# A change to a kernel

A Trainium2 kernel in raw Bass. Each change is traced through the code before it is run; then its result is given, and at the end why.

## The inputs

From the reference program:

~~~python
D_MODEL = 1024
BATCH = 1
SEQ = 512
DEPTH = 4
CHUNK = 64
N_META = 16
N_MIXERS = 3
N_POOL_LAYERS = (DEPTH + 2) // 3
N_DIFF_LAYERS = (DEPTH + 1) // 3
N_CONV_LAYERS = DEPTH // 3
POOL_WINDOWS = (2, 4, 8, 16)
POOL_GROUP = D_MODEL // len(POOL_WINDOWS)
DA_HEADS = 8
DA_HEAD_DIM = D_MODEL // (2 * DA_HEADS)
Q_BLOCK = 128
REL_BUCKETS = 32
REL_MAX_DIST = 128
CONV_WIDTH = 31
FFN_HIDDEN = ((8 * D_MODEL + 3 * 256 - 1) // (3 * 256)) * 256
RMS_EPS = 1e-6
LN_EPS = 1e-5
SUBLN_EPS = 1e-5
kernel_name = 'hybrid_pool_diffattn_conformer_trunk'
_drawn_inputs = setup_inputs
def setup_inputs(seed: int = 0) -> dict:
    key = jax.random.key(seed)
    ks = jax.random.split(key, 32)
    D, F = D_MODEL, FFN_HIDDEN
    return {
        'x': _normal(ks[0], (BATCH, SEQ, D), 1.0),
        'meta_tokens': _normal(ks[1], (N_META, D), 1.0),
        'norm_mix_g': 1.0 + _normal(ks[2], (DEPTH, D), 0.05),
        'norm_ffn_g': 1.0 + _normal(ks[3], (DEPTH, D), 0.05),
        'final_norm_g': 1.0 + _normal(ks[4], (D,), 0.05),
        'rel_bias_table': _normal(ks[5], (REL_BUCKETS, DA_HEADS), 0.5),
        'pool_w': _normal(ks[6], (N_POOL_LAYERS, len(POOL_WINDOWS), POOL_GROUP, POOL_GROUP), POOL_GROUP ** -0.5),
        'pool_b': _normal(ks[7], (N_POOL_LAYERS, D), 0.02),
        'pool_scale': 0.5 + _normal(ks[8], (N_POOL_LAYERS, D), 0.05),
        'attn_w_qkv': _normal(ks[9], (N_DIFF_LAYERS, D, 3 * D), D ** -0.5),
        'attn_w_o': _normal(ks[10], (N_DIFF_LAYERS, D, D), D ** -0.5),
        'attn_lambda_q1': _normal(ks[11], (N_DIFF_LAYERS, DA_HEAD_DIM), 0.1),
        'attn_lambda_k1': _normal(ks[12], (N_DIFF_LAYERS, DA_HEAD_DIM), 0.1),
        'attn_lambda_q2': _normal(ks[13], (N_DIFF_LAYERS, DA_HEAD_DIM), 0.1),
        'attn_lambda_k2': _normal(ks[14], (N_DIFF_LAYERS, DA_HEAD_DIM), 0.1),
        'attn_subln_g': 1.0 + _normal(ks[15], (N_DIFF_LAYERS, 2 * DA_HEAD_DIM), 0.05),
        'conv_w_in': _normal(ks[16], (N_CONV_LAYERS, D, 2 * D), D ** -0.5),
        'conv_b_in': _normal(ks[17], (N_CONV_LAYERS, 2 * D), 0.02),
        'conv_dw_w': _normal(ks[18], (N_CONV_LAYERS, CONV_WIDTH, D), CONV_WIDTH ** -0.5),
        'conv_dw_b': _normal(ks[19], (N_CONV_LAYERS, D), 0.02),
        'conv_ln_g': 1.0 + _normal(ks[20], (N_CONV_LAYERS, D), 0.05),
        'conv_ln_b': _normal(ks[21], (N_CONV_LAYERS, D), 0.02),
        'conv_w_out': _normal(ks[22], (N_CONV_LAYERS, D, D), D ** -0.5),
        'conv_b_out': _normal(ks[23], (N_CONV_LAYERS, D), 0.02),
        'ffn_w_gate': _normal(ks[24], (DEPTH, D, F), D ** -0.5),
        'ffn_w_up': _normal(ks[25], (DEPTH, D, F), D ** -0.5),
        'ffn_w_down': _normal(ks[26], (DEPTH, F, D), F ** -0.5),
    }
def setup_inputs(seed=0):
    import zlib
    import numpy as np
    out = dict(_drawn_inputs(seed))
    spreads = {}
    factors = {'conv_b_in': 6.062, 'conv_dw_b': 3.624, 'conv_ln_b': 6.416, 'conv_b_out': 4.35}
    for name, (base, spread) in spreads.items():
        noise = np.random.default_rng([zlib.crc32(name.encode()), seed]).standard_normal(out[name].shape)
        drawn = base * np.exp(spread * noise) if base else spread * noise
        out[name] = __import__('jax').numpy.asarray(drawn.astype(out[name].dtype))
    for name, factor in factors.items():
        out[name] = (out[name] * factor).astype(out[name].dtype)
    return out
~~~

## The kernel

This version passes the check below. Parts that the changes do not touch are left out, as marked.

~~~python
import math
from contextlib import ExitStack
import numpy as np
import concourse.bass as bass
from concourse import mybir
F32 = mybir.dt.float32
F32R = mybir.dt.float32r
I32 = mybir.dt.int32
ALU = mybir.AluOpType
ACT = mybir.ActivationFunctionType
ds = bass.ds
P = 128
D = 1024
SEQ = 512
META = 16
TOK = META + SEQ
HALF = TOK // 2
# ... lines 18 to 20 left out
HEADS = 8
HEAD_DIM = 64
# ... lines 23 to 35 left out
TILE_ROWS = (P, P, P, TOK - LAST - OVER - P, LAST)
# ... lines 37 to 42 left out
QT = SEQ // P
# ... lines 44 to 60 left out
LATE_HEADS = 2
# ... lines 62 to 109 left out
            phase(f"down{layer}", [LAST_F * P] * NB)
    first["down3"] = len(cols)
    cols.extend([SLOT] * LAST_F)
    return cols, first
def pairs_done(first, t):
    return FFN_PAIRS * sum(t >= first[f"down{layer}"] for layer in range(4))
class Placer:
    def __init__(self, nc, offset, end):
        self.nc, self.offset, self.end = nc, offset, end
    def __call__(self, name, shape, dt=F32):
        tensor = self.nc.alloc_sbuf_tensor_at(name, shape, dt, offset=self.offset)
        self.offset += -(-4 * int(np.prod(shape[1:])) // 32) * 32
        assert self.offset <= self.end, (name, self.offset - self.end)
        return tensor
class Memory:
    def __init__(self, nc, ctx):
        words = nc.sbuf_bytes_remaining // 4 - 16
        base = -(-nc.sbuf_base // 32) * 32
        end = nc.sbuf_base + 4 * words
        ctx.enter_context(nc.sbuf_tensor("arena", [P, words], F32))
        new = Placer(nc, base, end)
        self.h = new("h", [P, NB * TOK])
        self.y_hi = new("y_hi", [P, NB * TOK], F32R)
        self.y_lo = new("y_lo", [P, NB * TOK], F32R)
        self.w_raw = new("w_raw", [P, SLOTS, SLOT])
        self.w_hi = new("w_hi", [P, SLOTS, SLOT], F32R)
        self.w_lo = new("w_lo", [P, SLOTS, SLOT], F32R)
        self.ident = new("ident", [P, P])
# ... lines 138 to 145 stand in the diff
        self.row_parts = new("row_parts", [P, 2 * QT])
        self.lam_s = new("lam_s", [P, 8])
        self.neg_lam = self.lam_s[:, 4:5]
        self.sub_gain = self.lam_s[:, 5:6]
        self.pool_bs = new("pool_bs", [P, 2, NB])
        keep = new.offset
        new = Placer(nc, keep, end)
        self.z_hi = new("z_hi", [P, TILES, D], F32R)
        z_lo_at = new.offset
        self.z_lo = new("z_lo", [P, TILES, D], F32R)
        self.bands = new("bands", [P, 4, BANDS], F32R)
        self.x_square = new("x_square", [P, NB * TOK])
        self.lam_rows = new("lam_rows", [P, 4, HEAD_DIM])
        self.lam_prod = new("lam_prod", [P, HEAD_DIM])
        self.table = new("table", [HEADS, BUCKETS])
        self.rel = new("rel", [HEADS, REL_PITCH])
        self.vec_rows = new("vec_rows", [ROWS, D])
        self.x_rows = new("x_rows", [P, TILES, D])
        new = Placer(nc, z_lo_at, z_lo_at + 4 * TILES * D)
        self.bands_raw = new("bands_raw", [P, 4, LOW0])
        new = Placer(nc, keep, z_lo_at)
        self.row_squares = new("row_squares", [P, TILES, D])
        new = Placer(nc, keep, end)
        self.hid_hi = new("hid_hi", [P, NB * TOK], F32R)
        self.hid_lo = new("hid_lo", [P, NB * TOK], F32R)
        t_at = new.offset
        self.t_hi = new("t_hi", [P, PRODUCTS, 4, HALF], F32R)
        t_lo_at = new.offset
        self.t_lo = new("t_lo", [P, PRODUCTS, 4, HALF], F32R)
        mix_at = new.offset
# ... lines 176 to 179 left out
        new = Placer(nc, keep + 4 * 4 * TOK, keep + 4 * 8 * TOK)
        self.x_low = new("x_low", [P, 4 * TOK])
        new = Placer(nc, keep + 4 * 12 * TOK, keep + 4 * 16 * TOK)
        self.x_high = new("x_high", [P, 4 * TOK])
        new = Placer(nc, mix_at, end)
        self.gate4 = new("gate4", [P, 4, HALF])
        self.up4 = new("up4", [P, 4, HALF])
        new = Placer(nc, keep, end)
# ... lines 188 to 190 left out
        self.k = new("k", [P, TOK])
        self.v = new("v", [P, TOK])
        self.q_hi = new("q_hi", [P, TOK], F32R)
        self.q_lo = new("q_lo", [P, TOK], F32R)
        self.k_hi = new("k_hi", [P, TOK], F32R)
        self.k_lo = new("k_lo", [P, TOK], F32R)
        self.v_hi = new("v_hi", [P, 5, P], F32R)
        self.v_lo = new("v_lo", [P, 5, P], F32R)
        self.wt_hi = new("wt_hi", [P, QT - 1, QT * P], F32R)
        self.wt_lo = new("wt_lo", [P, QT - 1, QT * P], F32R)
        self.wtm_hi = new("wtm_hi", [META, 5, P], F32R)
        self.wtm_lo = new("wtm_lo", [META, 5, P], F32R)
        self.scores = new("scores", [P, 2, TOK])
        self.weights0 = new("weights0", [P, TOK])
        self.weights1 = new("weights1", [P, TOK])
        self.weights_meta = new("weights_meta", [P, P])
        self.o_raw = new("o_raw", [P, TOK])
        self.o_sq = self.sumsq
        self.o_diag = self.square
        row_maxima = new("row_maxima", [P, 8])
        self.row_max, self.row_max1, self.neg_max = (row_maxima[:, 2 * n:2 * n + 2] for n in range(3))
        row_sums = new("row_sums", [P, 16])
        self.row_sum, self.row_eps = row_sums[:, 0:10], row_sums[:, 10:15]
        self.row_ratio = row_maxima[:, 6:7]
        self.o_x = new("o_x", [P, 5])
# ... lines 216 to 223 stand in the diff
        self.cv_sig = new("cv_sig", [P, TOK])
        self.cv_u = new("cv_u", [P, UPAD + TOK])
        self.cv_odd = new("cv_odd", [P, TOK])
        self.cv = new("cv", [P, NB * TOK])
        self.cv_sum = new("cv_sum", [P, TOK])
        self.cv_mean = new("cv_mean", [P, TOK])
        self.cv_square = new("cv_square", [P, NB * TOK])
        self.u_hi = new("u_hi", [P, 2, UPAD + TOK], F32R)
        self.u_lo = new("u_lo", [P, 2, UPAD + TOK], F32R)
        self.vec_hi = new("vec_hi", [P, NB * ROWS], F32R)
        self.vec_lo = new("vec_lo", [P, NB * ROWS], F32R)
        conv_at = new.offset
        self.cv_hi = new("cv_hi", [P, NB * TOK], F32R)
        self.cv_lo = new("cv_lo", [P, NB * TOK], F32R)
        new = Placer(nc, conv_at, new.offset)
        self.tap_hi = new("tap_hi", [P, 2, TENSOR_TAPS, P], F32R)
        self.tap_lo = new("tap_lo", [P, 2, TENSOR_TAPS, P], F32R)
        new = Placer(nc, t_at, t_lo_at)
        self.out_rows = new("out_rows", [P, QT, D])
        self.gain_rows = new("gain_rows", [P, D])
        self.out_squares = new("out_squares", [P, D])
class Semaphores:
    def __init__(self, sem):
        self.vec_in = sem("vec_in")
        self.lam_in = sem("lam_in")
# ... lines 249 to 300 left out
        self.turned = sem("turned")
# ... lines 302 to 307 left out
        self.o_diagonal = sem("o_diagonal")
# ... lines 309 to 350 left out
def wait(eng, sem, value):
    if not (isinstance(value, int) and value <= 0):
# ... lines 353 to 359 left out
def turn_number(h, what):
    if isinstance(h, int) and h == 1:
        return {"v": 0, "w01": 1, "w2": 2}[what]
    if isinstance(h, int) and h == HEADS + 1:
        return 6 * h - 9 + {"w3": 0, "sums": 1, "o": 2}[what]
    return h * 6 + ({"w3": 0, "v": 1, "sums": 2, "w01": 3, "o": 4, "w2": 5}[what] - 9)
def split_number(h, what):
    if isinstance(h, int) and h == 1:
# ... lines 368 to 374 left out
def trunk(nc, a, out):
# ... lines 376 to 378 left out
    with ctx:
# ... lines 380 to 383 left out
        ps = ctx.enter_context(nc.psum_tensor("ps", [P, 8, 512], F32))
# ... lines 385 to 418 left out
        def _(sp):
# ... lines 420 to 435 left out
            def load(off, i, per, src, at_col, width):
                slot = off % SLOTS
                sp.dma_start(m.w_raw[:, slot, at_col:at_col + width].rearrange("p (k c) -> p k c", k=src.shape[1]),
# ... lines 439 to 463 left out
            def load_ffn(layer):
                wg, wu, wd = (a[name][layer] for name in ("ffn_w_gate", "ffn_w_up", "ffn_w_down"))
                part0, down0 = first[f"part{layer}"], first[f"down{layer}"]
                def load_product_pair(i, q):
                    f0 = HEAD_F + 2 * q
                    for slot, (w, f) in enumerate(((wg, f0 + 1), (wg, f0), (wu, f0 + 1), (wu, f0))):
# ... lines 470 to 474 left out
                def load_part(i, j):
                    for c in range(4):
# ... lines 477 to 480 left out
                        rows = wd[0:4 * P, :] if j == 0 else wd[ds(i * (4 * P) + 4 * j * P, 4 * P), :]
                        load(c, 0, 4, rows[:, c * 2 * P:(c + 1) * 2 * P].rearrange("(k p) c -> p k c", p=P), 0, SLOT)
# ... lines 483 to 501 left out
            for n, name in enumerate(("attn_lambda_q1", "attn_lambda_k1", "attn_lambda_q2", "attn_lambda_k2")):
                sp.dma_start(m.lam_rows[:, n, :], a[name].to_broadcast([P, HEAD_DIM])).then_inc(s.lam_in, 16)
# ... lines 504 to 507 left out
            w = a["attn_w_qkv"][0]
            with sp.Fori(0, HEADS) as i:
                for c, (k0, n, c0) in enumerate(((0, 8, 0), (0, 8, D), (0, 4, 2 * D), (4, 4, 2 * D))):
                    free(t0 + c, i, 4)
                    load(t0 + c, i, 4, columns(w, k0 * P, n * P, i * P + c0), 0, n * P)
            load_out("attn_out", a["attn_w_o"][0], (8,), 4)
            load_ffn(1)
            w = a["conv_w_in"][0]
            load_pairs("conv_in", w[:, 0:D], w[:, D:2 * D], NB)
            load_out("conv_out", a["conv_w_out"][0], (8,), 4)
            load_ffn(2)
            load_pool("pool3", 1)
            load_ffn(3)
            sp.wait_ge(s.products, 2 * PRODUCTS * pair_of(3, FFN_PAIRS))
            sp.dma_start(m.gain_rows[:, :], a["final_norm_g"].rearrange("(o n) -> o n", o=1).to_broadcast([P, D]))\
                .then_inc(s.gain_in, 16)
            for i in range(QT):
                for ready, c in ((s.first_ready, 0), (s.second_ready, SEQ)):
                    sp.wait_ge(ready, i + 1)
                    sp.dma_start(out[0, i * P:(i + 1) * P, c:c + SEQ], m.out_rows[:, i, c:c + SEQ]).then_inc(s.out_done, 16)
            sp.wait_ge(s.out_done, 16 * 2 * QT)
        @block.gpsimd
        def _(pool):
            pool.memset(m.vec_rows[:, :], 0.0).then_inc(s.vec_zeroed, 1)
            pool.memset(m.tok_x[:, :], 1.0).then_inc(s.tok_cleared, 1)
            pool.memset(m.ident[:, :], 0.0)
            pool.memset(m.ones[:, :], 1.0)
            pool.drain()
            pool.affine_select(out=m.ident[:, :], in_=m.ident[:, :], compare_op=ALU.not_equal, fill=1.0, base=0,
                               pattern=[[-1, P]], channel_multiplier=1).then_inc(s.consts_ready, 1)
            pool.memset(m.bands_raw[:, :, :], 0.0)
            pool.drain()
            for g, win in enumerate(WINDOWS):
                for at in (BAND0, FIRST0):
                    pool.memset(m.bands_raw[:, g, at:at + BAND_N], 1.0 / win)
            pool.drain()
            for g, win in enumerate(WINDOWS):
                for t in range(win - 1):
                    pool.memset(m.bands_raw[:, g, FIRST0 + t:FIRST0 + t + 1], 1.0 / (t + 1))
            pool.drain()
            for at in (BAND0, FIRST0):
                t = m.bands_raw[:, :, at:at + BAND_N]
                pool.affine_select(out=t, in_=t, compare_op=ALU.is_ge, fill=0.0, base=0, pattern=[[0, 4], [1, BAND_N]],
                                   channel_multiplier=-1)
            pool.drain()
            for at in (BAND0, FIRST0):
                for g, win in enumerate(WINDOWS):
                    t = m.bands_raw[:, g, at:at + BAND_N]
                    pool.affine_select(out=t, in_=t, compare_op=ALU.is_ge, fill=0.0, base=win - 1, pattern=[[-1, BAND_N]],
                                       channel_multiplier=1)
            pool.drain()
            diagonal = m.ident[:, :].rearrange("p (o c) -> p o c", o=1).to_broadcast([P, 4, P])
            for at in (BAND0, FIRST0):
                t = m.bands_raw[:, :, at:at + P]
                e = pool.tensor_tensor(t, t, diagonal, ALU.subtract)
            e.then_inc(s.band_built, 1)
# ... lines 564 to 567 left out
                    pool.wait_ge(s.h_ready, NB * hn + 1)
                pool.memset(m.sumsq[:, :], 0.0)
                pool.drain()
                with pool.Fori(0, NB) as d:
                    if r in SUMS_OF_SQUARES:
                        pool.wait_ge(s.square_ready, d + (squares_before(r) + 1))
                        square = blk(m.cv_square if r == R_FFN2 else m.x_square, d)
                    else:
                        pool.wait_ge(s.h_ready, d + (NB * hn + 1))
                        pool.tensor_tensor(m.square[:, :], blk(m.h, d), blk(m.h, d), ALU.mult)
                        pool.drain()
                        square = m.square[:, :]
                    pool.tensor_tensor(m.sumsq[:, :], m.sumsq[:, :], square, ALU.add).then_inc(s.sumsq_ready, 1)
                    pool.drain()
            pool.wait_ge(s.table_in, 16)
            pool.memset(m.rel[:, REL_N:], 0.0)
            for i0, n, b in bucket_runs():
                last = pool.tensor_copy(m.rel[:, i0:i0 + n], m.table[:, b:b + 1].to_broadcast([HEADS, n]))
            pool.drain().then_inc(s.rel_ready, 1)
            sum_squares(R_FFN0, H_POOL0)
            sum_squares(R_ATTN, H_FFN0)
            pool.wait_ge(s.tile_used, first["attn"])
            pool.wait_ge(s.rel_out, 16)
            pool.dma_start(m.bias[:, :].rearrange("p (h n) -> p h n", h=HEADS),
                           bass.AP(rel_dram.tensor, -REL0 - BIAS0, [[REL_PITCH - 1, P], [P * REL_PITCH, HEADS], [1, TOK]]))\
# ... lines 593 to 598 stand in the diff
            pool.drain()
            pool.tensor_copy(m.bias_cur[:, :], m.bias[:, 0:TOK]).then_inc(s.bias_cur_ready, 1)
            def row_factors(hd):
                x, r, t, v = m.o_x[:, :], m.o_r[:, :], m.o_t[:, :], m.o_v[:, :]
                pool.wait_ge(s.o_guessed, hd + 1)
                for step in range(2):
                    pool.tensor_tensor(t, r, r, ALU.mult)
                    pool.drain()
                    pool.tensor_tensor(t, t, x, ALU.mult)
                    pool.drain()
                    if step == 0:
                        pool.tensor_scalar(v, t, 0.375, -1.25, ALU.mult, ALU.add)
                        pool.drain()
                        pool.tensor_tensor(t, v, t, ALU.mult)
                        pool.drain()
                        pool.tensor_scalar(t, t, 1.0, 1.875, ALU.mult, ALU.add)
                    else:
                        pool.tensor_scalar(t, t, -0.5, 1.5, ALU.mult, ALU.add)
# ... lines 617 to 626 stand in the diff
                row_factors(hd - 1)
            for hd in range(HEADS - LATE_HEADS + 1, HEADS):
                pool.wait_ge(s.scores_read, hd * 5)
                pool.tensor_copy(m.bias_cur[:, :], m.bias[:, hd * TOK:(hd + 1) * TOK]).then_inc(s.bias_cur_ready, 1)
            sum_squares(R_FFN1, H_ATTN)
            sum_squares(R_CONV, H_FFN1)
            pool.memset(m.cv_sum[:, :], 0.0)
            pool.drain()
            with pool.Fori(0, NB - 1) as d:
                pool.wait_ge(s.cv_ready, d + 1)
                pool.tensor_tensor(m.cv_sum[:, :], m.cv_sum[:, :], blk(m.cv, d), ALU.add).then_inc(s.cv_summed, 1)
                pool.drain()
            sum_squares(R_FFN2, H_CONV)
            pool.wait_ge(s.bands_out, 16)
            pool.wait_ge(s.tile_used, first["down2"] + 1)
            pool.dma_start(m.bands[:, :, :], bands_dram).then_inc(s.bands_in, 16)
            sum_squares(R_POOL3, H_FFN2)
            pool.wait_ge(s.tok_ready, 2)
            for d in range(NB):
                pool.wait_ge(s.y_ready, NB * Y_POOL3 + d + 1)
                pool.tensor_tensor(blk(m.h, d), blk(m.h, d), m.pool_bs[:, 1, d:d + 1].to_broadcast([P, TOK]), ALU.add)\
                    .then_inc(s.h_biased, 1)
            sum_squares(R_FFN3, H_POOL3)
        @block.tensor
        def _(pe):
            def chunk(bank, half, slot, col, x_hi, x_lo, begin, end):
                for w, xs in ((m.w_hi, (x_hi, x_lo)), (m.w_lo, (x_hi,))):
                    for n, x in enumerate(xs):
                        for hf in range(1 if half == SEQ else 2):
                            mm = pe.matmul(ps[:, bank + hf, 0:half], w[:, slot, col:col + P], x(hf),
# ... lines 657 to 660 left out
            def sum_tokens(r, starts=(0, 128, 256, 384, TOK - P), bank=7):
                pe.wait_ge(s.sumsq_ready, NB * (pool_sums(r) + 1))
                for n, t in enumerate(starts):
                    if t + P > TOK:
                        pe.matmul(ps[:, bank, n:n + 1], m.sumsq[:, TOK - P:TOK], m.ones[:, 0:1], start=True, stop=True)
                    rows = min(P, TOK - t)
                    mm = pe.matmul(ps[0:rows, bank, n:n + 1], m.sumsq[:, t:t + rows], m.ones[:, 0:1], start=True,
                                   stop=True)
                mm.then_inc(s.token_sums, 1)
            def sum_squares(r, square, between=None):
                nth = SUMS_OF_PAIRS.index(r)
                for j in range(PAIRS):
# ... lines 673 to 675 left out
                    for n, t in enumerate((0, 128, 256, 384, TOK - P)):
                        mm = pe.matmul(ps[:, 7, n * PAIRS + j:n * PAIRS + j + 1], blk(square, 2 * j, t, P),
                                       m.ones[:, 0:1], start=True, stop=True)
                mm.then_inc(s.token_sums, 1)
            def spread_rstd(r):
                pe.wait_ge(s.diag_ready, spreads(r) + 1)
                for hf in range(2):
                    mm = pe.matmul(ps[:, 6 + hf, 0:HALF], m.ones[:, :], m.square[:, hf * HALF:(hf + 1) * HALF],
                                   start=True, stop=True)
                mm.then_inc(s.rstd_sums, 1)
            def pool_layer(name, which, r, yn, hn):
                t0 = first[name]
                def rows_times_weights(i):
                    base = 2 * (i % 4)
                    rows = TILE_ROWS[i]
# ... lines 691 to 694 left out
                    for g in range(4):
# ... lines 696 to 698 left out
                        out = ps[0:rows, base + g // 2, (g % 2) * 256:(g % 2 + 1) * 256]
                        for k in range(2):
                            at = (2 * g + k) * TOK + TILE_STARTS[i]
                            for n, (y, w) in enumerate(((m.y_hi, m.w_hi), (m.y_lo, m.w_hi), (m.y_hi, m.w_lo))):
                                mm = pe.matmul(out, y[:, at:at + rows], w[:, (t0 + g) % SLOTS, k * 256:(k + 1) * 256],
# ... lines 704 to 720 left out
            def windows(d, which, hn):
# ... lines 722 to 733 left out
                for i, out, c0, c1 in ((1, low, P, CUT), (2, high, 0, WIDE), (3, high, OVER + P - CUT - 1, CUT), (4, high, WIDE - LAST, WIDE)):
                    hi, lo = z_of(i)
                    at = BAND0 + c0 + (CUT if i > 1 else 0) - TILE_STARTS[i]
                    for n, z in enumerate((hi, lo)):
# ... lines 738 to 740 left out
            def convolve(c, par):
                pe.wait_ge(s.taps_ready, c + 1)
                pe.wait_ge(s.u_lo_ready, c + 1)
                for tap in range(TENSOR_TAPS):
                    for n, (w, u) in enumerate(((m.tap_hi, m.u_hi), (m.tap_hi, m.u_lo), (m.tap_lo, m.u_hi))):
# ... lines 746 to 810 left out
            def out_layer(name, hn, x_hi, x_lo, split, per_round, ready, ready0, entry, t0=0, half=HALF):
                tile0 = first[name]
                per = per_round * len(split)
                def round_of(i, head):
                    for g in range(per_round):
# ... lines 816 to 821 left out
                        for c, n in enumerate(split):
# ... lines 823 to 854 left out
            def ffn(layer, r, yn, hn, t0=0, half=HALF, pooled=None):
# ... lines 856 to 861 left out
                def products(i, q, kind):
# ... lines 863 to 866 left out
                    def product(sub, t, bank):
                        for k in range(4):
                            at = sub * SUB + k * P
                            for n, (w, b) in enumerate(((hi, m.t_hi), (hi, m.t_lo), (lo, m.t_hi))):
                                mm = pe.matmul(ps[:, bank, 0:hw], w[:, at:at + P], b[:, t, k, 0:hw],
# ... lines 872 to 950 left out
                def down_rows():
# ... lines 952 to 954 left out
                    def rows_of(i, b, k0, k1):
                        at, c = META + i * P, b * SEQ
                        bank = ps[:, 2 * i + b, :]
                        if k0 == 0:
                            for d in range(4):
                                col = (4 * b + d) * TOK + at
                                pe.matmul(bank[:, d * P:(d + 1) * P], m.h[:, col:col + P], m.ident[:, :], start=d == 0,
                                          stop=False, is_transpose=True)
                        for k in range(k0, k1):
# ... lines 964 to 966 left out
                            for n, (x, w) in enumerate(((x_hi, w_hi), (x_lo, w_hi), (x_hi, w_lo))):
                                mm = pe.matmul(bank, x, w, start=False, stop=k == LAST_F - 1 and n == 2)
# ... lines 969 to 999 left out
            def project(h, par, c, k0, k1):
                head = isinstance(h, int) and h == 0
# ... lines 1002 to 1020 left out
            def score(h, par, j):
                wait(pe, s.scores_read, h * 5 + j)
                q0 = META + j * P if j < QT else 0
                for part, k0, k1 in score_parts(j):
                    col = part * HALF
                    for n, (q, k) in enumerate(((m.q_hi, m.k_hi), (m.q_lo, m.k_hi), (m.q_hi, m.k_lo))):
                        for c in range(2):
                            rows = slice(c * HEAD_DIM, (c + 1) * HEAD_DIM)
                            mm = pe.matmul(ps[:, (4, proj_banks(par, 1))[part] + c, col:col + k1 - k0], q[rows, q0:q0 + P],
                                           k[rows, k0:k1], start=n == 0, stop=n == 2)
                mm.then_inc(s.scores_done, 1)
            def turn_weights(h, tiles_j):
                for n, j in enumerate(tiles_j):
                    w = (m.weights0, m.weights1)[j % 2]
                    pe.wait_ge(s.weights_ready, h * 5 + (j + 1))
                    for i in range(j + 1):
                        col = (i * len(tiles_j) + n) * P
                        pe.transpose(ps[:, 7, col:col + P], w[:, META + i * P:META + (i + 1) * P], m.ident[:, :])
                    mm = pe.transpose(ps[:, 6, n * P:(n + 1) * P], w[:, 0:P], m.ident[:, :])
                return mm
            def weights_times_v(h):
                parts = [(0, META, m.wtm_hi[:, 0:QT, :].rearrange("p j e -> p (j e)"),
                          m.wtm_lo[:, 0:QT, :].rearrange("p j e -> p (j e)"), 0)]
                for i in range(QT):
                    row, cols_i = (i, slice(i * P, QT * P)) if i < QT - 1 else (1, slice(0, P))
                    parts.append((i + 1, P, m.wt_hi[:, row, cols_i], m.wt_lo[:, row, cols_i], i * P))
                for n, (vi, rows, hi, lo, q0) in enumerate(parts):
                    for x, (v, w) in enumerate(((m.v_hi, hi), (m.v_hi, lo), (m.v_lo, hi))):
                        pe.matmul(ps[:, 4, q0:QT * P], v[0:rows, vi, :], w, start=n == 0 and x == 0,
                                  stop=n == QT and x == 2)
                for x, (v, w) in enumerate(((m.v_hi, m.wtm_hi), (m.v_hi, m.wtm_lo), (m.v_lo, m.wtm_hi))):
                    mm = pe.matmul(ps[:, 5, 0:META], v[0:META, 0, :], w[:, QT, 0:META], start=x == 0, stop=x == 2)
                mm.then_inc(s.pv_done, 1)
            def o_sums(h):
                pe.wait_ge(s.o_squares, h + 1)
                for n in range(QT + 1):
                    q0 = META + n * P if n < QT else 0
                    mm = pe.matmul(ps[:, 6, n:n + 1], m.o_sq[:, q0:q0 + P], m.ones[:, 0:1], start=True, stop=True)
# ... lines 1059 to 1064 stand in the diff
            def turn_rows(rows, meta):
                for i, tile in enumerate(rows):
                    pe.transpose(ps[:, 7, i * P:(i + 1) * P], tile, m.ident[:, :])
                pe.transpose(ps[:, 6, 0:P], meta, m.ident[:, :]).then_inc(s.turned, 1)
            def banks67_free(h, what):
                wait(pe, s.turned_lo, turn_number(h, what))
            def attn_out(g, k):
                tile = first["attn_out"] + g
                if k == 0:
                    pe.wait_ge(s.lo_ready, tile + 1)
                    if g == 0:
                        pe.wait_ge(s.qkv_read, 3 * HEADS)
                    elif g == 1:
                        pe.wait_ge(s.scores_read, 5 * HEADS - 1)
                    elif g == 2:
                        pe.wait_ge(s.o_copied, HEADS)
                    elif g == 3:
                        pe.wait_ge(s.o_normed, HEADS)
                    elif g >= 4:
                        pe.wait_ge(s.h_ready, NB * H_ATTN + g - 3)
                pe.wait_ge(s.o_lo_ready, k + 1)
                mm = chunk(2 * (g % 4), HALF, tile % SLOTS, k * P, operand(m.o_hi, k, 0, HALF),
                           operand(m.o_lo, k, 0, HALF), k == 0, k == HEADS - 1)
                if k == HEADS - 1:
                    mm.then_inc(s.tile_used, 1)
            def turn_last_weights(h):
# ... lines 1091 to 1093 left out
                pe.transpose(ps[:, 6, P:2 * P], m.weights_meta[:, :], m.ident[:, :]).then_inc(s.turned, 1)
            def attention_step(h, par, proj, mid, old):
                h1, h2 = h - 1, h - 2
                last = isinstance(h, int) and h == HEADS
# ... lines 1098 to 1110 left out
                if proj and isinstance(h, int) and h == 0:
# ... lines 1112 to 1135 left out
                if proj and isinstance(h, int) and h == 0:
                    spread_rstd(R_ATTN)
                if mid:
                    banks67_free(h, "w01")
                    turn_weights(h1, (0, 1)).then_inc(s.turned, 1)
# ... lines 1141 to 1152 left out
                if mid:
                    banks67_free(h, "w2")
                    turn_weights(h1, (2,)).then_inc(s.turned, 1)
# ... lines 1156 to 1177 left out
            for i, n in enumerate(TILE_ROWS):
# ... lines 1179 to 1181 left out
                for d in range(NB):
                    mm = pe.transpose(ps[:, 2 * (i % 3) + d // 4, (d % 4) * P:(d % 4) * P + n],
                                      m.x_rows[0:n, i, d * P:(d + 1) * P], m.ident[0:n, 0:n])
                mm.then_inc(s.rows_turned, 1)
            pe.wait_ge(s.vec_in, 16 * 12)
            for d in range(NB):
                mm = pe.transpose(ps[:, 7, d * ROWS:(d + 1) * ROWS], m.vec_rows[:, d * P:(d + 1) * P],
                                  m.ident[0:ROWS, 0:ROWS])
# ... lines 1190 to 1206 left out
            for hf in range(2):
                pe.matmul(ps[:, 4 + hf, 0:HALF], m.ones[:, :], m.cv_sum[:, hf * HALF:(hf + 1) * HALF],
# ... lines 1209 to 1211 left out
            for hf in range(2):
                mm = pe.matmul(ps[:, 4 + hf, 0:HALF], m.ones[:, :], blk(m.cv, NB - 1, hf * HALF, HALF),
# ... lines 1214 to 1233 left out
        def _(act):
# ... lines 1235 to 1305 left out
            def ffn(layer, hn, yn, row, t0=0, n=TOK):
# ... lines 1307 to 1347 left out
                def unit(i, q, kind, begin, between, second, third):
                    begin()
                    act.wait_ge(s.products, i * 28 + (PRODUCTS * matrix_of(layer, q, kind) + 1))
                    bank, dst = (0, m.sumsq[:, 0:hw]) if kind == "gate" else (1, m.sumsq[:, HALF:HALF + hw])
                    act.activation(dst, ps[:, bank, 0:hw], ACT.Copy).then_inc(s.snaps, 1)
# ... lines 1353 to 1409 left out
            def exponentials(h, j):
                rows = P if j < QT else META
                keys = META + (j + 1) * P if j < QT else META
                act.wait_ge(s.scores_read, h * 5 + (j + 1))
                for c in range(2):
                    e = act.activation(m.scores[0:rows, c, 0:keys], m.scores[0:rows, c, 0:keys], ACT.Exp,
                                       bias=m.neg_max[0:rows, c:c + 1], accum_out=m.row_sum[0:rows, 5 * c + j:5 * c + j + 1])
                e.then_inc(s.exps_ready, 1)
            def weights_hi(h, what, j0, j1):
                act.wait_ge(s.turned, turn_number(h, what) + 1)
# ... lines 1420 to 1439 left out
            def attention_step(h, proj, mid, old):
                h1, h2 = h - 1, h - 2
                t0 = first["attn"]
                if not (isinstance(h, int) and h <= 2):
# ... lines 1444 to 1454 left out
                if mid:
                    act.wait_ge(s.turned, turn_number(h, "v") + 1)
# ... lines 1457 to 1474 left out
                if proj:
                    wait(act, s.scores_done, h * 5)
                    for c, (hi, x) in enumerate(((m.q_hi, m.q), (m.k_hi, m.k))):
# ... lines 1478 to 1485 left out
            for i, n in enumerate(TILE_ROWS):
# ... lines 1487 to 1497 left out
            act.dma_start(rel_dram, rel_once.rearrange("h (o n) -> h o n", o=1).to_broadcast([HEADS, P, REL_PITCH]))\
# ... lines 1499 to 1509 left out
            def conv_gate(c):
# ... lines 1511 to 1513 left out
                for tap in range(TENSOR_TAPS):
                    for dst, w in ((m.tap_hi, m.vec_hi), (m.tap_lo, m.vec_lo)):
                        e = act.activation(dst[:, par, tap, :], m.ident[:, :], ACT.Copy,
# ... lines 1517 to 1554 left out
        def _(dve):
            def split_lo(t, i, per, n):
# ... lines 1557 to 1560 left out
                dve.tensor_tensor(m.w_lo[:, slot, 0:n], m.w_raw[:, slot, 0:n],
                                  m.w_hi[:, slot, 0:n].bitcast(F32), ALU.subtract).then_inc(s.lo_ready, 1)
            def y_lo(d, yn, row, t0, n):
                dve.wait_ge(s.y_hi_ready, d + (NB * yn + 1))
                dve.scalar_tensor_tensor(out=blk(m.y_lo, d, t0, n), in0=blk(m.h, d, t0, n), scalar=vec_col(row, d),
                                         in1=blk(m.y_hi, d, t0, n).bitcast(F32), op0=ALU.mult, op1=ALU.subtract)\
# ... lines 1567 to 1589 left out
            def rstd_of(r, eps, n=5, spread=True):
# ... lines 1591 to 1604 left out
                for i in range(QT):
                    dve.tensor_scalar(m.square[:, i * P:(i + 1) * P], m.ident[:, :], m.tok_r[:, i:i + 1], None,
                                      ALU.mult)
                dve.tensor_scalar(m.square[:, QT * P:TOK], m.ident[:, P - META:P], m.tok_r[:, QT:QT + 1], None,
# ... lines 1609 to 1635 left out
            def pool_layer(name, which, r, yn, hn, row):
# ... lines 1637 to 1646 left out
                if name == "pool0":
# ... lines 1648 to 1650 left out
                    dve.tensor_tensor(m.bands[:, :, LOW0:BANDS], m.bands_raw[:, :, FIRST0:FIRST0 + EDGE],
                                      m.bands[:, :, FIRST0:FIRST0 + EDGE].bitcast(F32), ALU.subtract)\
# ... lines 1653 to 1663 left out
                for i in range(TILES):
# ... lines 1665 to 1667 left out
                    dve.scalar_tensor_tensor(out=two[0], in0=ps[0:n, base:base + 2, :], scalar=m.tok_r[0:n, i:i + 1],
                                             in1=two[1].bitcast(F32), op0=ALU.mult, op1=ALU.subtract)\
# ... lines 1670 to 1695 left out
            def ffn(layer, r, yn, row, t0=0, half=HALF):
# ... lines 1697 to 1707 left out
                def factor_lo(nth, first_t, n_t, src):
                    dve.wait_ge(s.t_hi_ready, 4 * layer + nth)
                    at = (slice(None), slice(first_t, first_t + n_t) if n_t > 1 else first_t, slice(None), slice(0, hw))
                    dve.tensor_tensor(m.t_lo[at], src, m.t_hi[at].bitcast(F32), ALU.subtract).then_inc(s.t_ready, 1)
                def factors_first():
                    low, high = x_blocks(True, hw), x_blocks(False, hw)
                    dve.wait_ge(s.x_made, 2 * layer + 1)
                    dve.tensor_tensor(low[:, 1], low[:, 1], low[:, 0], ALU.subtract)
                    factor_lo(1, B11, 1, low[:, 0])
                    factor_lo(2, B21, 2, high)
                def factors_second():
                    low, high = x_blocks(True, hw), x_blocks(False, hw)
                    dve.drain()
                    dve.tensor_tensor(high[:, 1], high[:, 1], low[:, 1], ALU.subtract)
                    dve.drain()
                    dve.tensor_tensor(high[:, 0], high[:, 0], high[:, 1], ALU.subtract)
                    dve.tensor_tensor(low[:, 0], high[:, 1], low[:, 0], ALU.subtract).then_inc(s.x_made, 1)
                def pair(f):
# ... lines 1726 to 1741 left out
                    dve.tensor_tensor(blk(m.hid_lo, f, t0, n), m.hid[:, 0:n], blk(m.hid_hi, f, t0, n).bitcast(F32),
                                      ALU.subtract).then_inc(s.hidden_ready, 1)
# ... lines 1744 to 1747 left out
                def operands_lo(i, q, kind, step):
# ... lines 1749 to 1751 left out
                    at = slice(sub * SUB, (sub + c1 - c0) * SUB)
                    dve.wait_ge(s.op_hi, i * 12 + (3 * mat + step))
                    dve.tensor_tensor(lo[:, at], raw_of(kind, c0, c1), hi[:, at].bitcast(F32), ALU.subtract)\
                       .then_inc(s.op_lo, 1)
                def other_sums(i, q, kind):
                    dve.drain()
                    dve.tensor_tensor(raw_of(kind, 2, 3), raw_of(kind, 0, 1), raw_of(kind, 2, 3), ALU.subtract)
                    dve.drain()
                    two = raw_of(kind, 0, 4).rearrange("p (b c) -> p b c", b=2)[:, :, SUB:2 * SUB]
                    s2 = raw_of(kind, 2, 3).rearrange("p (o c) -> p o c", o=1).to_broadcast([P, 2, SUB])
                    dve.tensor_tensor(two, two, s2, ALU.subtract).then_inc(s.sums_ready, 1)
# ... lines 1763 to 1767 left out
                def add_c11(i, q, kind):
# ... lines 1769 to 1772 left out
                    s1 = m.sumsq[:, at:at + hw].rearrange("p (o n) -> p o n", o=1).to_broadcast([P, 2, hw])
                    dve.tensor_tensor(dst[:, 0:2, 0:hw], ps[:, 2:4, 0:hw], s1, ALU.add).then_inc(s.c11_ready, 1)
                def add_c22(i, q, kind):
# ... lines 1776 to 1779 left out
                    g = dst[:, 1:2, 0:hw].to_broadcast([P, 2, hw])
# ... lines 1781 to 1793 left out
                def mixed_lo(i, q, b):
                    dve.wait_ge(s.mixed_hi, i * 2 + (pair_of(layer, q) + 1))
                    dve.tensor_tensor(hid_pair(m.hid_lo, b, t0, hw), four(m.up4, hw),
                                      hid_pair(m.hid_hi, b, t0, hw).bitcast(F32), ALU.subtract).then_inc(s.mixed, 1)
# ... lines 1798 to 1816 left out
                def tile_lo(i, j, c):
                    dve.wait_ge(s.hi_ready, i * 4 + (part0 + 4 * j + c + 1))
                    dve.tensor_tensor(m.w_lo[:, c, :], m.w_raw[:, c, :], m.w_hi[:, c, :].bitcast(F32), ALU.subtract)\
# ... lines 1820 to 1863 left out
                if layer == 3:
                    for c in range(SLOTS, LAST_F):
                        at = slice((c - SLOTS) * SLOT, (c - SLOTS + 1) * SLOT)
                        dve.wait_ge(s.hi_ready, down0 + c + 1)
                        dve.tensor_tensor(m.y_lo[:, at], m.w_raw[:, (down0 + c) % SLOTS, :], m.y_hi[:, at].bitcast(F32),
                                          ALU.subtract).then_inc(s.lo_ready, 1)
                    return
                out_rounds(f"down{layer}", 1, 2, half, t0, None, yn, row, (0, 2, 4, 6))
            def row_maxima(h, par, j):
                rows = P if j < QT else META
# ... lines 1874 to 1880 left out
                for part, k0, k1 in score_parts(j):
                    top = (m.row_max, m.row_max1)[part]
                    for c in range(2):
                        bank = (4, proj_banks(par, 1))[part] + c
                        dve.tensor_tensor_reduce(out=m.scores[0:rows, c, k0:k1],
                                                 in0=ps[0:rows, bank, part * HALF:part * HALF + k1 - k0],
                                                 in1=m.bias_cur[0:rows, col + k0:col + k1], scale=1.0,
                                                 scalar=m.row_max[0:rows, c:c + 1] if part else LOWEST,
                                                 op0=ALU.add, op1=ALU.max, accum_out=top[0:rows, c:c + 1])
                    dve.drain()
                dve.tensor_scalar(m.neg_max[0:rows, :], top[0:rows, :], -1.0, None, ALU.mult)\
                   .then_inc(s.scores_read, 1)
            def combine(h, j):
                rows = P if j < QT else META
# ... lines 1895 to 1897 left out
                dve.reciprocal(m.row_ratio[0:rows, :], m.row_sum[0:rows, 5 + j:6 + j])
                dve.drain()
                dve.tensor_scalar(m.row_ratio[0:rows, :], m.row_ratio[0:rows, :], m.row_sum[0:rows, j:j + 1],
                                  m.neg_lam[0:rows, 0:1], ALU.mult, ALU.mult)
                dve.drain()
                dve.scalar_tensor_tensor(out=w[0:rows, 0:keys], in0=m.scores[0:rows, 1, 0:keys],
                                         scalar=m.row_ratio[0:rows, 0:1], in1=m.scores[0:rows, 0, 0:keys],
# ... lines 1905 to 1909 left out
            def weights_lo(h, what, j0, j1):
# ... lines 1911 to 1913 left out
                at = (slice(None), slice(0, keys), slice(j0 * P, (j1 + 1) * P))
                dve.tensor_tensor(m.wt_lo[at], ps[:, 7, 0:keys * n * P].rearrange("p (i e) -> p i e", e=n * P),
                                  m.wt_hi[at].bitcast(F32), ALU.subtract)
                if j1 == QT - 1:
                    dve.tensor_tensor(m.wt_lo[:, 1, 0:P], ps[:, 7, keys * P:QT * P], m.wt_hi[:, 1, 0:P].bitcast(F32),
                                      ALU.subtract)
                dve.tensor_tensor(m.wtm_lo[:, j0:last, :],
                                  ps[0:META, 6, 0:(last - j0) * P].rearrange("p (j e) -> p j e", e=P),
                                  m.wtm_hi[:, j0:last, :].bitcast(F32), ALU.subtract).then_inc(s.turned_lo, 1)
            def guess_factors(h, step):
                dve.wait_ge(s.turned, turn_number(step, "sums") + 1)
                dve.scalar_tensor_tensor(out=m.o_x[:, :], in0=ps[:, 6, 0:QT + 1], scalar=1.0 / P,
                                         in1=m.row_eps[:, :], op0=ALU.mult, op1=ALU.add).then_inc(s.turned_lo, 1)
                if isinstance(h, int) and h >= HEADS - LATE_HEADS:
                    dve.wait_ge(s.o_diagonal, h)
                rsqrt_seed(m.o_x[:, :], m.o_r[:, :]).then_inc(s.o_guessed, 1)
                if not (isinstance(h, int) and h >= HEADS - LATE_HEADS):
                    return
                rsqrt_steps(m.o_x[:, :], m.o_r[:, :], m.o_t[:, :])
                for j in range(QT):
                    dve.tensor_scalar(m.o_diag[:, j * P:(j + 1) * P], m.ident[:, :], m.o_r[:, j:j + 1], None, ALU.mult)
                dve.tensor_scalar(m.o_diag[0:META, QT * P:TOK], m.ident[0:META, 0:META], m.o_r[0:META, QT:QT + 1],
                                  None, ALU.mult).then_inc(s.o_diagonal, 1)
            def norm_rows(h, step):
                dve.wait_ge(s.turned, turn_number(step, "o") + 1)
# ... lines 1939 to 1944 left out
            def o_lo(h):
                dve.wait_ge(s.o_hi_ready, h + 1)
                dve.tensor_tensor(blk(m.o_lo, h), m.o_raw[:, :], blk(m.o_hi, h).bitcast(F32), ALU.subtract)\
# ... lines 1948 to 1953 left out
            def attention_step(h, par, proj, mid, old):
                h1, h2 = h - 1, h - 2
                t0 = first["attn"]
                if not (isinstance(h, int) and h <= 2):
# ... lines 1958 to 1968 left out
                if proj:
                    if isinstance(h, int) and h == 0:
# ... lines 1971 to 1973 left out
                if mid:
                    dve.wait_ge(s.turned_hi, split_number(h, "v") + 1)
                    dve.tensor_tensor(m.v_lo[:, 1:, :], ps[:, 7, :].rearrange("p (j e) -> p j e", j=QT),
                                      m.v_hi[:, 1:, :].bitcast(F32), ALU.subtract)
                    dve.tensor_tensor(m.v_lo[0:META, 0, :], ps[0:META, 6, 0:P], m.v_hi[0:META, 0, :].bitcast(F32),
                                      ALU.subtract).then_inc(s.turned_lo, 1)
# ... lines 1980 to 2001 left out
                if proj:
                    read_projection(h, par, 2, m.v, 1.0)
                    for c, (lo, hi, x) in enumerate(((m.q_lo, m.q_hi, m.q), (m.k_lo, m.k_hi, m.k))):
                        dve.wait_ge(s.qk_hi_ready, h * 2 + (c + 1))
                        dve.tensor_tensor(lo[:, :], x[:, :], hi[:, :].bitcast(F32), ALU.subtract)\
# ... lines 2007 to 2015 left out
            for i, n in enumerate(TILE_ROWS):
# ... lines 2017 to 2035 left out
            dve.scalar_tensor_tensor(out=m.neg_lam[:, :], in0=m.lam_s[:, 3:4], scalar=-LAM_INIT,
                                     in1=m.lam_s[:, 2:3], op0=ALU.add, op1=ALU.subtract)
# ... lines 2038 to 2051 left out
            dve.tensor_tensor(m.vec_lo[:, :], m.vec[:, :], m.vec_hi[:, :].bitcast(F32), ALU.subtract)\
# ... lines 2053 to 2057 left out
            def conv_block(c):
# ... lines 2059 to 2072 left out
                for n, tap in enumerate(range(TENSOR_TAPS, TAPS)):
# ... lines 2074 to 2083 left out
                    if n == 3:
                        dve.wait_ge(s.u_hi_ready, c + 1)
                        dve.tensor_tensor(m.u_lo[:, par, :], m.cv_u[:, :], m.u_hi[:, par, :].bitcast(F32),
                                          ALU.subtract).then_inc(s.u_lo_ready, 1)
                    if n == 9 and not (isinstance(c, int) and c == 0):
# ... lines 2089 to 2100 left out
            for c in range(NB):
                dve.tensor_tensor(blk(m.cv, c), blk(m.cv, c), m.cv_mean[:, :], ALU.subtract)\
# ... lines 2103 to 2109 left out
            def cv_lo(c):
                dve.wait_ge(s.cv_hi_ready, c + 1)
                dve.tensor_tensor(blk(m.cv_lo, c), blk(m.cv, c), blk(m.cv_hi, c).bitcast(F32), ALU.subtract)\
# ... lines 2113 to 2154 left out
~~~

## The check

Each version is built for the chip and then run in the instruction-level simulator with its race detector on. The run must end, and the outputs must be finite and agree with the reference within bounds. A version can fail by a data race, a semaphore race, a deadlock, NaN or inf, wrong values, a read of memory that it has not written, or a refusal by the build. The simulator fills memory that was never written with NaN and refuses most reads of bytes that still belong to an earlier tile.

## Change 1, to the kernel above

~~~diff
--- before.py
+++ after.py
@@ -138,8 +138,10 @@
         self.ones = new("ones", [P, P])
         self.vec = new("vec", [P, NB * ROWS])
         self.rstd = new("rstd", [P, TOK])
+        sumsq_at = new.offset
         self.sumsq = new("sumsq", [P, TOK])
         self.square = new("square", [P, TOK])
+        tok_at = new.offset
         self.tok_x = new("tok_x", [P, 8])
         self.tok_r = new("tok_r", [P, 8])
         self.tok_t = new("tok_t", [P, 8])
@@ -216,8 +218,15 @@
         self.o_r = new("o_r", [P, 5])
         self.o_t = new("o_t", [P, 5])
         self.o_v = new("o_v", [P, 5])
+        self.o_f_hi = new("o_f_hi", [P, 5], F32R)
+        self.o_f_lo = new("o_f_lo", [P, 5], F32R)
         self.o_hi = new("o_hi", [P, NB * TOK], F32R)
         self.o_lo = new("o_lo", [P, NB * TOK], F32R)
+        self.ones_r = new("ones_r", [P, P], F32R)
+        new = Placer(nc, sumsq_at, tok_at)
+        self.o_diag_lo = new("o_diag_lo", [P, TOK], F32R)
+        self.o_diag_hi = new("o_diag_hi", [P, TOK], F32R)
+        self.o_diagonals = self.o_diag_hi, self.o_diag_lo
         new = Placer(nc, keep, end)
         self.cv_a = new("cv_a", [P, TOK])
         self.cv_gate = new("cv_gate", [P, TOK])
@@ -593,6 +602,7 @@
                 .then_inc(s.bias_in, 16)
             pool.memset(m.weights_meta[:, :], 0.0)
             pool.memset(m.row_sum[:, :], 1.0)
+            pool.tensor_copy(m.ones_r[:, :], m.ones[:, :])
             pool.wait_ge(s.bias_in, 16)
             for hd in range(HEADS):
                 pool.memset(m.bias[0:CHUNK, hd * TOK + BIAS0 + CHUNK:(hd + 1) * TOK], MASKED)
@@ -617,10 +627,20 @@
                     pool.drain()
                     pool.tensor_tensor(r, t, r, ALU.mult)
                     pool.drain()
-                for j in range(QT):
-                    pool.tensor_scalar(m.o_diag[:, j * P:(j + 1) * P], m.ident[:, :], m.o_r[:, j:j + 1], None, ALU.mult)
-                pool.tensor_scalar(m.o_diag[0:META, QT * P:TOK], m.ident[0:META, 0:META], m.o_r[0:META, QT:QT + 1],
-                                   None, ALU.mult).then_inc(s.o_diagonal, 1)
+                pool.tensor_copy(m.o_f_hi[:, :], r)
+                pool.drain()
+                pool.tensor_tensor(m.o_f_lo[:, :], r, m.o_f_hi[:, :].bitcast(F32), ALU.subtract)
+                ident4 = m.ident[:, :].rearrange("p (o c) -> p o c", o=1).to_broadcast([P, QT, P])
+                for n, f in enumerate((m.o_f_hi, m.o_f_lo)):
+                    if n == 1:
+                        pool.drain()
+                    d = m.o_diagonals[n]
+                    pool.tensor_tensor(d[:, 0:QT * P].rearrange("p (j c) -> p j c", j=QT), ident4,
+                                       f[:, 0:QT].bitcast(F32).rearrange("p (j o) -> p j o", o=1).to_broadcast([P, QT, P]),
+                                       ALU.mult)
+                    e = pool.tensor_tensor(d[0:META, QT * P:TOK], m.ident[0:META, 0:META],
+                                           f[0:META, QT:QT + 1].bitcast(F32).to_broadcast([META, META]), ALU.mult)
+                e.then_inc(s.o_diagonal, 1)
             with pool.Fori(1, HEADS - LATE_HEADS + 1) as hd:
                 pool.wait_ge(s.scores_read, hd * 5)
                 pool.tensor_copy(m.bias_cur[:, :], m.bias[:, ds(hd * TOK, TOK)]).then_inc(s.bias_cur_ready, 1)
@@ -1059,6 +1079,13 @@
                 mm.then_inc(s.turned, 1)
             def spread_factors(h):
                 pe.wait_ge(s.o_diagonal, h + 1)
+                if not (isinstance(h, int) and h >= HEADS - LATE_HEADS):
+                    for cols_n, bank, width, rows in ((slice(0, QT * P), 7, QT * P, P), (slice(QT * P, TOK), 6, META, META)):
+                        for n, d in enumerate(m.o_diagonals):
+                            mm = pe.matmul(ps[:, bank, 0:width], m.ones_r[0:rows, :], d[0:rows, cols_n], start=n == 0,
+                                           stop=n == 1)
+                    mm.then_inc(s.turned, 1)
+                    return
                 pe.matmul(ps[:, 7, 0:QT * P], m.ones[:, :], m.o_diag[:, 0:QT * P], start=True, stop=True)
                 pe.matmul(ps[:, 6, 0:META], m.ones[0:META, :], m.o_diag[0:META, QT * P:TOK], start=True, stop=True)\
                     .then_inc(s.turned, 1)
~~~

### Trace

1. The diff by hunk.
- Memory, first hunk: records `sumsq_at` and `tok_at` around `sumsq` and `square`.
- Memory, second hunk: adds `o_f_hi`, `o_f_lo` [P,5] and `ones_r` [P,P], and lays `o_diag_lo` over `sumsq` and `o_diag_hi` over `square`.
- Pool setup: copies `ones` into `ones_r`.
- `row_factors`: replaces five `tensor_scalar` with a hi/lo split of `r` and four broadcast products; one `o_diagonal` increment.
- `spread_factors`: for heads not late, four F32R matmuls into banks 7 and 6; one `turned` increment.

2. The overlay. `TOK` is 528, so a row is 2112 bytes, which is 66 units of 32. `o_diag_lo` is exactly `sumsq`, `o_diag_hi` exactly `square`, and the placer ends at `tok_at`, so its assert holds. `self.o_sq = self.sumsq` and `self.o_diag = self.square` were set earlier, so `o_diag_lo` shares bytes with `o_sq`, a new sharing.

3. Space. Growth is 32 + 32 + 512 = 576 bytes. With four slots of 1024 words (`SLOTS` and `SLOT` are left out, so inferred from `free(t0 + c, i, 4)` and n*P = 1024): h, y_hi, y_lo 50688; weights 49152; ident and ones 1024; rstd, sumsq, square 6336; tok, parts, lam, pool_bs 224; vec 32 bytes per row, near 1600. That puts `keep` near 109024. Attention, taking the left-out lines as `bias`, `bias_cur` and `q`: 21120; k to k_lo 12672; v pair 5120; wt 12288; wtm 5120; scores 4224; weights 4224 and 512; o_raw 2112; small 224; new 64; o pair 33792; ones_r 512. Sum 101984, total near 211008. The Trainium skill gives about 208 KiB, 212992 bytes. About 1.9 KB is left, before the 64-byte trim and whatever else the base takes. It appears to fit, but the estimate rests on unseen lines.

4. Does `ones_r` get written over live FFN0 data? The copy follows `pool.wait_ge(s.tile_used, first["attn"])`, after all earlier weight tiles have been consumed by matmuls, and it stands with `memset(m.weights_meta...)`, which relies on the same wait. Its source `ones` was set by Pool and drained at the start. The reader waits `o_diagonal >= h + 1`, reached after many Pool drains. Closed by those drains.

5. Pool hazards in `row_factors`. `r` is finished and drained before `tensor_copy(m.o_f_hi, r)`; a drain precedes the subtract; n = 0 uses only `o_f_hi`; a drain comes before n = 1 reads `o_f_lo`. For the next head, `o_f_hi` is rewritten after several drains. The last product carries the increment while the product before it, d[:, 0:512] of `o_diag_lo`, has no drain after it. Can the increment fire early? The skill says the GPSIMD queue is strict FIFO per Q7 core and that an instruction completes when all eight cores are done, idle ones sending a dummy request. Each core reaches its share of the last instruction after its share of the earlier one, so the increment covers both.

6. Shapes and legality. `ident4` is [P,4,P]; `f[:, 0:QT]` becomes [P,4,1] broadcast to [P,4,P]; the output view is [P,4,P]. The meta product is [16,16] from a [16,1] broadcast. All operands are SBUF, which Pool may use. Column 4 of rows 16 to 127 of `r` comes from full 128-row sums, so it is finite; only rows 0:META of it are used. The F32R tensors are written under F32R names; only the Pool engine as an F32R writer is unlike the printed VectorE cases, and the Trainium skill does not say that it is refused.

7. Is `o_diag_lo` written while `o_sq` is still being read? Pool waits `o_guessed >= hd + 1`. DVE gives that after `turned` for "sums", the increment following `o_sums(h)`. For hd = 0, 3 and 5 the same chain holds, so the matmul reads of `o_sq` for that head are complete.

8. Is `o_sq` for the next head written before PE has read `o_diag_lo`? Turn numbers per step are w3 0, v 1, sums 2, w01 3, o 4, w2 5. In step h, `spread_factors(h-2)` is turn 4. Squares of head h-1 come from its output, which needs `pv_done` for h-1, and its weights finish with w3 in step h+1. Thus PE runs spread(h-2), then w2, then w3 of the next step, then weights times v. The skill states that MATMULs start and complete in program order, so `pv_done` of h-1 implies that the spread reads ended. The line that writes `o_sq` is left out; being squares of that output, it must follow `pv_done`. This closes for hd 0 (steps 2 and 3), 3 and 5.

9. `o_diag_hi` over `square`. Its previous reader, spread(hd-1), precedes `o_sums(hd)` on PE, which gates `o_guessed`. For hd = 0 the earlier user is `spread_rstd(R_ATTN)` in step 0, before any sums. For late heads 6 and 7, DVE writes `o_diag` after `turned` sums of that head, hence after spread(5), and also waits `o_diagonal >= h`, so Pool is done. Late heads keep the F32 matmuls.

10. Late-head dispatch. Pool runs heads 0 to 5 (Fori 1 to 6, hd - 1). `spread_factors` takes the new route unless h is an int of at least 6. A register h in the loop also takes the new route. Pool and PE split at the same head, provided the register loop stops before 6; the left-out loop bounds served the same int test in `guess_factors`.

11. PE details. Bank 7: `ones_r[0:128,:]` against 512 columns, start on hi, stop on lo. Bank 6: K = 16, 16 columns, likewise. Each group finishes before the next and they use different banks, so no zero region is cleared mid-group. Rows 0:META of the tail are written in both diagonals. F32R with K = 16 and N = 16 already appears in `weights_times_v`. `mm.then_inc(s.turned, 1)` fires once on the last matmul, so turn counts are unchanged. The old matmul pair used the same banks under the same caller's bank wait; the read of the sums in bank 6 precedes `o_guessed`.

12. Values. A diagonal times ones spreads f_hi and f_lo, each summed with zeros in fp32; hi plus lo restores `r` nearly to fp32. `ones` is exact in F32R. The sum lands on every partition as before.

13. After attention, Pool's next memset of `sumsq` is in `sum_squares(R_FFN1, H_ATTN)`, reached only after head work; PE's last use of `o_diag_lo` is spread(5), far ahead of the attention output that this phase's h depends on. The shift of `o_hi` and `o_lo` by 64 bytes stays, apart from the last bytes of `o_lo`, inside areas the FFN buffers already overlapped.

14. Weighing. No certain fault was found. The riskiest new access is the Pool write of `o_diag_lo` into the bytes of `o_sq`, closed on one side by `pool.wait_ge(s.o_guessed, hd + 1)` and on the other by PE order up to `mm.then_inc(s.pv_done, 1)`. The residual risks are the space margin and a builder rule on Pool writing F32R. The forecast is a pass.

Verdict before the run: it passes the check (chance of passing: 79 in 100).

### Result

The version passed the check. It also gave the right result on a Trainium2 chip.

## Why change 1 passed

A near version read memory that it had not written, or went out of bounds:

~~~text
RuntimeError: Attempt to read data for sbuf tensor ones_56 (id: 14) accessed memory that's potentially conflicting with
  - ones_r_57 (line 120, 
~~~

From that version to this one:

~~~diff
--- before.py
+++ after.py
@@ -136,12 +136,11 @@
         self.w_lo = new("w_lo", [P, SLOTS, SLOT], F32R)
         self.ident = new("ident", [P, P])
-        ones_at = new.offset
         self.ones = new("ones", [P, P])
-        self.ones_r = Placer(nc, ones_at, new.offset)("ones_r", [P, P], F32R)
         self.vec = new("vec", [P, NB * ROWS])
         self.rstd = new("rstd", [P, TOK])
+        sumsq_at = new.offset
         self.sumsq = new("sumsq", [P, TOK])
-        square_at = new.offset
         self.square = new("square", [P, TOK])
+        tok_at = new.offset
         self.tok_x = new("tok_x", [P, 8])
         self.tok_r = new("tok_r", [P, 8])
@@ -224,6 +223,9 @@
         self.o_hi = new("o_hi", [P, NB * TOK], F32R)
         self.o_lo = new("o_lo", [P, NB * TOK], F32R)
-        diag_hi = Placer(nc, square_at, square_at + 4 * TOK)("o_diag_hi", [P, TOK], F32R)
-        self.o_diagonals = (diag_hi[:, :], new("o_diag_lo", [P, TOK], F32R)[:, :])
+        self.ones_r = new("ones_r", [P, P], F32R)
+        new = Placer(nc, sumsq_at, tok_at)
+        self.o_diag_lo = new("o_diag_lo", [P, TOK], F32R)
+        self.o_diag_hi = new("o_diag_hi", [P, TOK], F32R)
+        self.o_diagonals = self.o_diag_hi, self.o_diag_lo
         new = Placer(nc, keep, end)
         self.cv_a = new("cv_a", [P, TOK])
@@ -541,5 +543,4 @@
             pool.memset(m.ones[:, :], 1.0)
             pool.drain()
-            pool.tensor_copy(m.ones_r[:, :], m.ones[:, :])
             pool.affine_select(out=m.ident[:, :], in_=m.ident[:, :], compare_op=ALU.not_equal, fill=1.0, base=0,
                                pattern=[[-1, P]], channel_multiplier=1).then_inc(s.consts_ready, 1)
@@ -602,4 +603,5 @@
             pool.memset(m.weights_meta[:, :], 0.0)
             pool.memset(m.row_sum[:, :], 1.0)
+            pool.tensor_copy(m.ones_r[:, :], m.ones[:, :])
             pool.wait_ge(s.bias_in, 16)
             for hd in range(HEADS):
~~~

The easiest place to break is a second name over live bytes. The check refuses most reads of bytes that still belong to another tensor. The message shows this for a read of `ones` conflicting with `ones_r`.

The near version placed `ones_r` at `ones_at` and filled it by `pool.tensor_copy(m.ones_r[:, :], m.ones[:, :])` during setup. `ones` is never rewritten, so a later read of it met the other owner. The message does not name the reading instruction; likely it is a matmul on `m.ones`. The passing version gives `ones_r` bytes apart from `ones`, after `o_lo` in the attention area, and makes the copy after `pool.wait_ge(s.tile_used, first["attn"])`.

It still aliases two buffers, `o_diag_lo` on `sumsq` and `o_diag_hi` on `square`, but those are rewritten under a name before that name is read. `pool.memset(m.sumsq[:, :], 0.0)` restores `sumsq` after attention, and late heads rewrite `m.o_diag` before the F32 matmuls. For `o_sq` the writing line is left out.

Order holds too: `pool.wait_ge(s.o_guessed, hd + 1)` puts the overwrite of `o_sq` after its matmul reads. PE program order up to `pv_done` covers the reverse, provided the left-out write of `o_sq` follows `pv_done`, because the Trainium skill says MATMULs complete in program order.

The trace in hindsight. Steps 7 to 9 decided the ordering of the two diagonals, and their turn numbers agree with `turn_number`. The recount of step 3 gives the same 101984, 211008 and about 1.9 KB. Step 2 noted the new sharing, and steps 7 to 9 treated it as an ordering matter only; none tested which name owns the bytes at each read, which is the near version's fault, though step 13 cites the memset that restores `sumsq`. Steps 3, 8, 10 and 13 leaned on left-out lines: sizes, the writer of `o_sq`, the loop bounds, the FFN areas. The run settles the space doubt and the F32R output of a Pool instruction for the build; the right result on the chip supports step 5's single increment in that run.

To carry over. When a change lays a new tensor over an old one's bytes, check besides ordering that every later read under the old name follows a rewrite under that name. A constant that is never rewritten, such as `ones`, needs bytes of its own while it is still read.
